# A change to a kernel

A Trainium2 kernel in raw Bass. Each change is traced through the code before it is run; then its result is given, and at the end why.

## The inputs

From the reference program:

~~~python
D_MODEL = 1024
BATCH = 1
SEQ = 256
DEPTH = 2
CHUNK = 64
EXPAND = 2
D_INNER = EXPAND * D_MODEL
POOL_WINDOWS = (2, 4, 8, 16)
N_POOL_GROUPS = len(POOL_WINDOWS)
POOL_GROUP = D_INNER // N_POOL_GROUPS
HGRN_HEAD_DIM = 128
HGRN_HEADS = D_INNER // HGRN_HEAD_DIM
N_MIXERS = 2
N_POOL_LAYERS = (DEPTH + 1) // 2
N_HGRN_LAYERS = DEPTH // 2
EPS = 1e-6
DEPTH_2 = 1
GRID_W = 64
CTX_LEN = 256
HEAD_DIM = 64
ATT_W = D_MODEL // 2
NA_HEADS = ATT_W // HEAD_DIM
NA_ROWS_MAX = 8
NA_COLS = 16
NA_QCOLS = 16
SG_W = D_MODEL // 4
SG_GROUPS = 4
SG_CHUNK = 128
CV_W = D_MODEL // 4
CV_GROUPS = 4
CV_KERNEL = 31
MIX_W = ATT_W + SG_W + CV_W
N_IN = 3 * ATT_W + 2 * SG_W + 2 * CV_W
D_FF = 256 * ((8 * D_MODEL // 3 + 255) // 256)
FFN_KERNEL = 3
NEG_INF = -1e30
_drawn_inputs = setup_inputs
def setup_inputs(seed=0):
    out = dict(first_inputs(seed))
    for name, value in second_inputs(seed + 1).items():
        if name != "x":
            out[name + "_2"] = value
    return out
def setup_inputs(seed=0):
    import zlib
    import numpy as np
    out = dict(_drawn_inputs(seed))
    spreads = {}
    factors = {'norm1_g_2': 5.311,
     'na_rpb_2': 8.0,
     'sg_norm_g_2': 8.0,
     'sg_norm_b_2': 24.314,
     'sg_b_2': 4.881,
     'cv_b_2': 64.0,
     'cv_norm_g_2': 57.764,
     'cv_norm_b_2': 180.524,
     'norm2_g_2': 3.556,
     'ffn_conv_b_2': 23.274}
    for name, (base, spread) in spreads.items():
        noise = np.random.default_rng([zlib.crc32(name.encode()), seed]).standard_normal(out[name].shape)
        drawn = base * np.exp(spread * noise) if base else spread * noise
        out[name] = __import__('jax').numpy.asarray(drawn.astype(out[name].dtype))
    for name, factor in factors.items():
        out[name] = (out[name] * factor).astype(out[name].dtype)
    return out
~~~

## The kernel

This version passes the check below. Parts that the changes do not touch are left out, as marked.

~~~python
from contextlib import ExitStack
import concourse.bass as bass
from concourse import mybir
P = 128
TOK = 256
D = 1024
KD = D // P
INNER = 2048
KI = INNER // P
HEADS = KI
ATT = 512
NA_HEADS = 8
# ... lines 13 to 34 left out
    def up(self, instruction, *key, by=1):
        instruction.then_inc(self.h, by)
        self.n += by
        if key:
            self.table[(self.name,) + key] = self.n
        return self.n
# ... lines 41 to 60 left out
class Unit:
    def __init__(self, parts, k0, c0):
        self.parts, self.k0, self.c0 = parts, k0, c0
        self.k, self.n = parts[0].shape[1], sum(p.shape[2] for p in parts)
        self.width = self.k * self.n
class Kernel:
# ... lines 67 to 71 left out
    def at(self, offset, name, shape, dt=F32):
        return self.nc.alloc_sbuf_tensor_at(name, [P] + shape, dt, offset=offset)
# ... lines 74 to 77 left out
        return (n * (1 if dt == U8 else 4) + 31) // 32 * 32
    def new(self, name, shape, dt=F32):
        t = self.at(self.top, name, shape, dt)
        self.top += self.size(shape, dt)
        assert self.top <= self.nc.sbuf_usable_end, (name, self.top)
        return t
    def memory(self):
        nc, new = self.nc, self.new
        self.top = (nc.sbuf_base + 63) // 64 * 64
        raw_at = self.top
        self.raw = [new(f"raw{j}", [UNIT]) for j in range(RAWS)]
        self.w_lo = [self.at(raw_at + j * UNIT * 4, f"w_lo{j}", [UNIT], F32R) for j in range(RAWS)]
        self.w_hi = [new(f"w_hi{j}", [UNIT], F32R) for j in range(RING)]
        self.x_tok = new("x_tok", [2, D])
# ... lines 92 to 97 stand in the diff
        self.sel = new("sel", [2, P])
        self.tables = [new(f"table{n}", [w]) for n, w in enumerate(self.TABLES)]
        self.s_pad = new("s_pad", [KD, 32])
        self.ada = new("ada", [3, 512])
        self.lb = new("lb", [4, KI])
        self.mask_diag = new("mask_diag", [P], U8)
        self.mask_level = new("mask_level", [7, 64], U8)
        self.rstd = new("rstd", [2, TOK])
        self.eps = new("eps", [2])
        self.nstat = new("nstat", [2, 8])
        self.stats = new("stats", [2, 8])
        self.soft = new("soft", [4, 4])
        self.hstat = new("hstat", [3, 2, 4])
        K, base = 1024, self.top
        def at(kb, name, shape, dt=F32):
            assert base + int(kb * K) + self.size(shape, dt) <= nc.sbuf_usable_end, name
            return self.at(base + int(kb * K), name, shape, dt)
# ... lines 115 to 163 left out
        self.QT = at(40, "QT", [4, TOK])
        self.WS = self.rstd[:, :, :].rearrange("p a (b q) -> p (a b) q", b=2)
        self.ada_raw += [at(74 + 8 * n, f"ada_raw{3 + n}", [UNIT]) for n in range(2)]
        self.EE = [self.at(x_at + 2 * n * K, f"EE{n}", [512]) for n in range(4)]
        self.PT = [self.at(x_at + (8 + 4 * n) * K, f"PT{n}", [4, TOK]) for n in range(2)]
        self.PT += [at(90 + 4 * n, f"PT{2 + n}", [4, TOK]) for n in range(2)]
        self.m_row = at(56, "m_row", [D])
        self.h_shift = at(60, "h_shift", [D])
        self.h_gain = at(64, "h_gain", [D])
        self.e_row = at(68, "e_row", [D])
        self.XN3 = at(16, "XN3", [2, D])
        self.last_row = at(24, "last_row", [D])
        self.GP = [at(28 + 2.25 * j, f"GP{j}", [2, TOK + 2]) for j in range(2)]
# ... lines 177 to 182 stand in the diff
        self.bias_dram = nc.dram_tensor("bias", (P, 2 * NA_HEADS * TOK), F32, kind="Internal").ap()
        bank = self.stack.enter_context
        self.acc = [bank(nc.psum_tensor(f"acc{b}", [P, 512], F32)) for b in range(4)]
        self.misc = [bank(nc.psum_tensor(f"misc{b}", [P, 512], F32)) for b in range(4)]
        def signal(name):
            return Signal(nc, self.stack, name, self.table)
        self.raw_in = [signal(f"raw_in{j}") for j in range(RAWS)]
        self.hi_done = signal("hi_done")
        self.lo_done = signal("lo_done")
        self.unit_over = signal("unit_over")
        self.tile_done = signal("tile_done")
        self.acc_free = [signal(f"acc_free{b}") for b in range(4)]
        self.V = signal("vector_step")
        self.A = signal("scalar_step")
# ... lines 197 to 200 left out
        self.gain_in = {n: signal(f"gain_in_{n}") for n in ("first", "out", "ctx", "final", "in2", "ffn", "end")}
# ... lines 202 to 212 left out
    def slabs(self):
# ... lines 214 to 219 left out
        self.unit, self.slab, self.tiles_of, self.last_of = [], [], {}, {}
        uses, t, turn = [0] * 4, 0, 0
        def slab(tiles, *units, banks=None):
            nonlocal t, turn
            u = len(self.slab)
            self.slab.append(list(range(len(self.unit), len(self.unit) + len(units))))
            self.unit += units
            self.tiles_of[u] = tiles_of(tiles, banks)
            return u
        def tiles_of(tiles, banks=None):
# ... lines 230 to 243 left out
        for g in range(4):
            slab(2, *by_k(pool_in, g * 512))
            slab(4, *by_column(pool_in, INNER + g * 512))
            grp = h["pool_w_grp"][0][g:g + 1].rearrange("a (k p) n -> p (a k) n", k=4)
            slab(4, *by_k(grp, 0))
        self.u_pool_out = slab(2, *by_k(pool_out, 0))
        slab(2, *by_k(pool_out, 512))
        self.u_query, self.u_forget, self.u_wide = [], [], []
        for p in range(PAIRS):
            if p == 0:
                values = by_k(hgrn_in, 2 * INNER)
                early = slab(0, values[0])
                self.u_query.append(slab(2, Unit([hgrn_in[:, :, 0:256]], 0, 0), banks=(0, 1)))
                self.u_forget.append(slab(2, Unit([hgrn_in[:, :, INNER:INNER + 256]], 0, 0), banks=(0, 1)))
                self.u_wide.append(slab(2, values[1], banks=(2, 3)))
                self.slab[self.u_wide[0]] = self.slab[early] + self.slab[self.u_wide[0]]
                turn = 0
            else:
                self.u_query.append(slab(2, *by_column(hgrn_in, p * 256, 256)))
                self.u_forget.append(slab(2, *by_column(hgrn_in, INNER + p * 256, 256)))
                self.u_wide.append(slab(2, *by_k(hgrn_in, (2 + p % 2) * INNER + p // 2 * 512)))
        out = [by_k(hgrn_out, c * 512) for c in range(2)]
        self.u_hgrn_out = slab(2, *out[0][0:3])
        slab(2, *out[1][0:3])
        for c in range(2):
            self.slab[self.u_hgrn_out + c] += self.slab[slab(0, out[c][3])]
        self.u_k = slab(8, *by_column(w_in2, 512))
        self.u_cv = slab(4, *by_column(w_in2, 2048))
        self.u_sg = slab(4, *by_column(w_in2, 1536))
        self.u_v = slab(4, *by_k(w_in2, 1024))
        self.u_q = slab(4, *by_column(w_in2, 0))
        self.s_banks, self.o_bank = [(turn + n) % 4 for n in (1, 2, 3)], turn % 4
        self.tiles_of["att"] = tiles_of(4, (self.o_bank,) * 4)
        self.u_out2 = slab(2, *by_k(w_out2, 0), banks=self.s_banks[0:2])
        slab(2, *by_k(w_out2, 512), banks=(self.s_banks[2], self.o_bank))
        self.u_up, self.u_down = [], []
        for i in range(12):
            if i < 11:
                self.u_up.append(slab(4, *[Unit([w_up[:, :, m * DFF + i * 256:m * DFF + i * 256 + 256]], 0, m * 256)
                                           for m in range(2)]))
            if i:
                self.u_down.append(slab(0, Unit([w_down[:, 2 * i - 2:2 * i, :]], 2 * i - 2, 0)))
        self.split = -1
    def first(self, u, n=0):
        return self.slab[u][n]
    def load(self, v):
        sp, s, j = self.nc.sync, self.unit[v], v % RAWS
# ... lines 291 to 297 left out
    def over(self, signal, v):
        self.table[("over", v)] = (signal.name, signal.n)
    def wait_over(self, eng, v):
        name, n = self.table.get(("over", v), ("tile_done", 1))
        eng.wait_ge((self.tile_done if name == "tile_done" else self.unit_over).h, n)
    def hi(self, v):
        if v >= len(self.unit):
            return
        act, j, w = self.nc.scalar, v % RAWS, self.unit[v].width
# ... lines 307 to 309 left out
        self.hi_done.up(act.activation(self.w_hi[v % RING][:, 0:w], self.raw[j][:, 0:w], ACT.Copy), v)
    def lo(self, v):
        if v >= len(self.unit):
            return
        dve, j, w = self.nc.vector, v % RAWS, self.unit[v].width
# ... lines 315 to 317 left out
    def unit_ready(self, v):
        if v > self.split:
            self.nc.tensor.wait_ge(self.lo_done.h, self.lo_done[v])
            self.split = v
    def weights(self, v):
        s = self.unit[v]
        return [w[:, 0:s.width].rearrange("p (k n) -> p k n", k=s.k)
                for w in (self.w_hi[v % RING], self.w_lo[v % RAWS])]
    def project(self, u, n, col, X, K, ready=None):
        pe, (xh, xl) = self.nc.tensor, X
        t, b, use = self.tiles_of[u][n]
        v = next(v for v in self.slab[u] if self.unit[v].c0 <= col < self.unit[v].c0 + self.unit[v].n)
        (wh, wl), c = self.weights(v), col - self.unit[v].c0
        self.unit_ready(v)
        if use:
            pe.wait_ge(self.acc_free[b].h, use)
        o = self.acc[b][:, 0:TOK]
        for k in range(K):
            if ready:
                ready(k)
# ... lines 338 to 343 stand in the diff
        pe, (xh, xl) = self.nc.tensor, X
        K = K or sum(self.unit[v].k for v in units)
        for v in units:
            s, (wh, wl) = self.unit[v], self.weights(v)
            first, last = s.k0 == 0, s.k0 + s.k == K
            self.unit_ready(v)
            for half, n in enumerate(tiles):
                t, b, use = self.tiles_of[u][n]
                if use and first:
                    pe.wait_ge(self.acc_free[b].h, use)
                o, ts, c = self.acc[b][:, 0:width], slice(half * P, half * P + P), col - s.c0
                for k in range(s.k):
                    if ready:
                        ready(half, s.k0 + k)
                    x, y = xh[:, s.k0 + k, ts], xl[:, s.k0 + k, ts]
                    end = last and k == s.k - 1
                    pe.matmul(o, x, wh[:, k, c:c + width], start=first and k == 0, stop=False)
                    pe.matmul(o, x, wl[:, k, c:c + width], start=False, stop=False)
                    m = pe.matmul(o, y, wh[:, k, c:c + width], start=False, stop=end)
                if last:
                    assert self.tile_done.up(m) == t
                    self.over(self.tile_done, v)
            if not last:
                self.unit_over.up(m)
                self.over(self.unit_over, v)
            if between:
                between(v)
    def complete(self, eng, u, n):
        t, b, _ = self.tiles_of[u][n]
        eng.wait_ge(self.tile_done.h, t)
        return b
    def freed(self, u, n, instruction):
        instruction.then_inc(self.acc_free[self.tiles_of[u][n][1]].h, 1)
    def wait_freed(self, eng, u, n):
        _, b, use = self.tiles_of[u][n]
        eng.wait_ge(self.acc_free[b].h, use + 1)
# ... lines 380 to 397 left out
        self.A.up(self.nc.scalar.activation(junk, src, ACT.Square, bias=0.0,
                                            accum_out=self.nstat[:, half, (c or 0):(c or 0) + 1]),
                  "square", name, half, c or 0)
    def dve_part(self, name, half):
        dve = self.nc.vector
        dve.wait_ge(self.A.h, self.A["square", name, half, 0])
        self.V.up(dve.tensor_scalar(self.nstat[:, half, 2:3], self.nstat[:, half, 0:1], 1.0 / D, EPS, ALU.mult,
                                    ALU.add), "part", name, half)
# ... lines 406 to 418 left out
    def dve_scale(self, name, half, src, dst, gain, shift=None, parts=2):
        dve, wide = self.nc.vector, D // parts
        for c in range(parts):
            f = slice(c * wide, c * wide + wide)
            n = self.V.up(dve.scalar_tensor_tensor(out=dst[:, half, f], in0=src[:, half, f],
                                                   scalar=self.nstat[:, half, 4:5], in1=gain[:, f],
                                                   op0=ALU.mult, op1=ALU.mult), "scaled", name, half, c)
            if shift is not None:
                dve.wait_ge(self.V.h, n)
                self.V.up(dve.tensor_tensor(dst[:, half, f], dst[:, half, f], shift[:, f], ALU.add),
# ... lines 429 to 444 left out
    def act_high(self, name, half, c, hi):
        act = self.nc.scalar
        act.wait_ge(self.T.h, self.T["turned", name, half, c])
        self.A.up(act.activation(hi[:, 4 * c:4 * c + 4, half * P:half * P + P], self.turned(name, half, c), ACT.Copy),
# ... lines 449 to 459 left out
    def both_ready(self, name):
        def wait(k):
            if k % 4 == 0:
                self.nc.tensor.wait_ge(self.V.h, self.V["xl", name, 1, k // 4])
        return wait
# ... lines 465 to 489 left out
    def pool_start(self):
# ... lines 491 to 494 left out
        G.up(pool.affine_select(out=ident[:, :], in_=ident[:, :], compare_op=ALU.not_equal, fill=1.0,
                                base=0, pattern=[[-1, P]], channel_multiplier=1), "ident")
# ... lines 497 to 499 left out
        for n in range(4):
            w = 2 << n
            for c0, c1 in ((0, 256), (256, 384)):
                bb = band[:, n, c0:c1]
                pool.wait_ge(G.h, m)
                t = G.up(pool.affine_select(out=bb, in_=bb, compare_op=ALU.is_ge, fill=0.0, base=0,
                                            pattern=[[1, c1 - c0]], channel_multiplier=-1))
                pool.wait_ge(G.h, t)
                G.up(pool.affine_select(out=bb, in_=bb, compare_op=ALU.is_ge, fill=0.0, base=w - 1,
                                        pattern=[[-1, c1 - c0]], channel_multiplier=1), "band")
# ... lines 510 to 525 left out
    def dve_start(self):
        dve, V = self.nc.vector, self.V
# ... lines 528 to 539 left out
        self.dve_low("x", 0, 0, self.XH, self.XL)
        self.dve_low("x", 0, 1, self.XH, self.XL)
        self.lo(0)
        self.dve_low("x", 1, 0, self.XH, self.XL)
        self.dve_low("x", 1, 1, self.XH, self.XL)
# ... lines 545 to 550 left out
        for n in range(4):
            f = V.up(dve.tensor_scalar(self.first_of[:, n, :], self.iota_i[:, :], float(2 << n), 0.5 ** (n + 1),
                                       ALU.min, ALU.mult))
# ... lines 554 to 557 left out
        f = V.up(dve.tensor_tensor(self.band[:, :, 0:16], self.band[:, :, 0:16], self.first_of[:, :, :], ALU.mult))
# ... lines 559 to 574 left out
    def dve_bounds(self):
        dve, V, lb = self.nc.vector, self.V, self.lb
        dve.wait_ge(self.A.h, self.A["bounds"])
        t = V.up(dve.tensor_tensor(lb[:, 2, :], lb[:, 0, :], lb[:, 1, :], ALU.add))
# ... lines 579 to 581 left out
        V.up(dve.tensor_tensor(lb[:, 3, :], lb[:, 0, :], lb[:, 2, :], ALU.mult))
        t = V.up(dve.tensor_tensor(lb[:, 1, :], lb[:, 1, :], lb[:, 2, :], ALU.mult))
        dve.wait_ge(V.h, t)
        t = V.up(dve.tensor_tensor(lb[:, 0, :], lb[:, 3, :], lb[:, 1, :], ALU.add))
# ... lines 586 to 588 left out
        V.up(dve.tensor_scalar(lb[:, 1, :], lb[:, 0, :], -1.0, 1.0, ALU.mult, ALU.add), "lb")
    def act_start(self):
        act, A = self.nc.scalar, self.A
# ... lines 592 to 597 left out
        self.act_high("x", 0, 0, self.XH)
        self.act_high("x", 0, 1, self.XH)
        self.hi(0)
        self.act_high("x", 1, 0, self.XH)
        self.act_high("x", 1, 1, self.XH)
# ... lines 603 to 646 left out
    def dve_ada(self, g):
# ... lines 648 to 650 left out
        self.V.up(dve.tensor_tensor(self.ada[:, g, :], self.misc[1][:, :], self.ada[:, g, :], ALU.add),
# ... lines 652 to 689 left out
    def pool_bias(self):
# ... lines 691 to 698 left out
        for a in range(2):
            for r in range(2):
                u = 4 + 4 * a + 2 * r
                pool.wait_ge(self.tile_done.h, self.tiles_of[u][0][0])
# ... lines 703 to 707 left out
                pool.wait_ge(self.tile_done.h, self.tiles_of[u + 1][0][0])
# ... lines 709 to 714 left out
    def pe_pool(self):
        pe, X = self.nc.tensor, (self.XH, self.XL)
        for g in range(4):
            u = 3 * g
            self.project_tokens(u, (0, 1), self.slab[u], 0, 512, X, self.half_ready("x") if g == 0 else None,
                                self.pe_between)
            for n in range(4):
                self.project(u + 1, n, n * P, X, KD)
# ... lines 723 to 739 left out
            for n in range(4):
                self.project(u + 2, n, n * P, (self.p_hi, self.p_lo), 4)
            self.pe_between(self.first(u + 2))
    def act_pool(self):
        act = self.nc.scalar
        for g in range(4):
# ... lines 746 to 749 left out
            for half in range(2):
                b = self.complete(act, u, half)
                self.freed(u, half, act.activation(self.v_tok[:, half, :], self.acc[b][:, :], ACT.Copy))
            self.hi(self.first(u, 1) + RING)
            for n in range(2):
                act.wait_ge(self.T.h, self.T["pooled", g, n])
                pt = self.misc[2 + n][:, :].rearrange("p (k t) -> p k t", k=2)
                if g:
                    act.wait_ge(self.tile_done.h, self.tiles_of[u - 1][3][0])
                self.A.up(act.activation(self.p_hi[:, 2 * n:2 * n + 2, :], pt, ACT.Copy), "p_hi", g, n)
            if g:
                act.wait_ge(self.V.h, self.V["m_lo", 4 * g - 1])
            for n in range(4):
                b = self.complete(act, u + 1, n)
                self.freed(u + 1, n, act.activation(self.sg[:, n, :], self.acc[b][:, 0:TOK], ACT.Silu, bias=0.0))
# ... lines 765 to 769 left out
            for n in range(4):
                self.wait_freed(act, u + 2, n)
                self.A.up(act.activation(self.MH[:, 4 * g + n, :], self.sg[:, n, :], ACT.Copy), "m_hi", 4 * g + n)
# ... lines 773 to 777 left out
        dve, V = self.nc.vector, self.V
# ... lines 779 to 900 left out
        dve, V, AT, misc = self.nc.vector, self.V, self.AT[h], self.misc
# ... lines 902 to 938 left out
        act, A = self.nc.scalar, self.A
# ... lines 940 to 953 left out
        dve, V = self.nc.vector, self.V
# ... lines 955 to 998 left out
        dve, V, QK, DD = self.nc.vector, self.V, self.QK[p % 2], self.DD
# ... lines 1000 to 1019 left out
    def pe_hgrn(self):
        X = (self.XH, self.XL)
# ... lines 1022 to 1048 left out
    def act_hgrn(self):
        act, A, acc = self.nc.scalar, self.A, self.acc
# ... lines 1051 to 1101 left out
        dve, V = self.nc.vector, self.V
# ... lines 1103 to 1246 left out
    def dve_out1(self):
# ... lines 1248 to 1278 left out
        dve.wait_ge(self.tile_done.h, self.tiles_of[u0 + 1][1][0])
# ... lines 1280 to 1282 left out
        for half in range(2):
            for c in range(2):
                self.dve_low("in2", half, c, self.XH, self.XL)
        self.lo(self.first(u0, 3) + RING)
        self.lo(self.first(u0 + 1, 3) + RING)
    def sp_second(self):
        sp, h = self.nc.sync, self.h
        sp.wait_ge(self.tile_done.h, self.tiles_of[self.u_hgrn_out + 1][1][0])
# ... lines 1291 to 1304 left out
        self.sp_stream(self.first(self.u_k) + 8, self.first(self.u_up[0]) + 1)
        for a in range(KD + 6, 3 * KD):
            self.ada_load(a)
        sp.wait_ge(self.tile_done.h, self.tiles_of["att"][3][0])
        self.gain_in["ffn"].up(sp.dma_start(self.h_gain[:, :], self.spread("norm2_g_2", 0, D, P)), "all", by=16)
        self.sp_stream(self.first(self.u_up[0]) + 1, self.first(self.u_up[0]) + 4)
        self.gain_in["end"].up(sp.dma_start(self.last_row[:, :], self.spread("final_norm_g_2", 0, D, P)), "all", by=16)
        self.sp_stream(self.first(self.u_up[0]) + 4, len(self.unit))
    def pe_in2(self):
        pe, X, HC = self.nc.tensor, (self.XH, self.XL), (self.HCH, self.HCL)
        k, cv, sg, v, q = self.u_k, self.u_cv, self.u_sg, self.u_v, self.u_q
        for n in range(4):
            self.project(k, n, n * P, HC, KD)
# ... lines 1318 to 1321 left out
        for n in range(4):
            self.project(k, 4 + n, n * P, X, KD, self.both_ready("in2") if n == 0 else None)
        for n in range(4):
            self.project(cv, n, n * P, X, KD)
# ... lines 1326 to 1329 left out
        for n in range(2):
            self.project(sg, n, n * P, X, KD)
        self.project_tokens(sg, (2, 3), self.slab[sg][1:], 256, 256, X)
        self.project_tokens(v, (0, 1), self.slab[v], 0, 512, X)
        self.project_tokens(v, (2, 3), self.slab[v], 0, 512, HC)
# ... lines 1335 to 1342 left out
        for n in range(4):
            self.project(q, n, n * P, X, KD)
    def act_in2(self):
        act, A, acc = self.nc.scalar, self.A, self.acc
        k, cv, sg, v, q = self.u_k, self.u_cv, self.u_sg, self.u_v, self.u_q
        for n in range(4, 8):
            b = self.complete(act, k, n)
            self.freed(k, n, act.activation(self.KT[:, n - 4, 0:TOK], acc[b][:, 0:TOK], ACT.Copy))
            if n in (5, 7):
                self.hi(self.first(k, n // 2 - 2) + RING)
        for f in range(2):
            b = self.complete(act, cv, 2 + f)
            self.freed(cv, 2 + f, act.activation(self.CA[:, f, :], acc[b][:, 0:TOK], ACT.Sigmoid, bias=0.0))
        for f in range(2):
            self.hi(self.first(cv, f) + RING)
        for n in range(2):
            b = self.complete(act, sg, n)
            self.freed(sg, n, act.activation(self.U[:, n, :], acc[b][:, 0:TOK], ACT.Gelu_apprx_tanh, bias=0.0))
        self.hi(self.first(sg, 0) + RING)
        for n in range(2):
            b = self.complete(act, sg, 2 + n)
            self.freed(sg, 2 + n, act.activation(self.VG[:, n, :], acc[b][:, 0:TOK], ACT.Gelu_apprx_tanh, bias=0.0))
# ... lines 1365 to 1369 left out
        for n in range(4):
            b = self.complete(act, v, n)
            self.freed(v, n, act.activation(self.VV[:, n, :], acc[b][:, :], ACT.Copy))
        for n in range(2):
            self.hi(self.first(v, n) + RING)
        for n in range(4):
            b = self.complete(act, q, n)
            self.freed(q, n, act.activation(self.QT[:, n, :], acc[b][:, 0:TOK], ACT.Copy, scale=0.125))
            if n == 1:
                act.wait_ge(self.V.h, self.V["gated2"])
                A.up(act.activation(self.MIXH[:, 4:6, :], self.U[:, :, :], ACT.Copy), "mix_gate")
                self.hi(self.first(q, 0) + RING)
        self.hi(self.first(q, 1) + RING)
    def conv_taps(self, k0, k1):
        dve, V, u = self.nc.vector, self.V, self.u_cv
        for k in range(k0, k1):
            for f in range(2):
                w, x = self.param("cv_w_2", 2 * k + f), self.CP[:, f, k:k + TOK]
                if k == 0:
                    self.wait_freed(dve, u, f)
                    V.up(dve.tensor_scalar(self.CA[:, f, :], x, w, self.param("cv_b_2", f), ALU.mult, ALU.add),
                         "tap", k, f)
                else:
                    dve.wait_ge(V.h, V["tap", k - 1, f])
                    V.up(dve.scalar_tensor_tensor(out=self.CA[:, f, :], in0=x, scalar=w, in1=self.CA[:, f, :],
                                                  op0=ALU.mult, op1=ALU.add), "tap", k, f)
    def dve_in2(self):
        dve, V, acc = self.nc.vector, self.V, self.acc
# ... lines 1398 to 1402 left out
        for f in range(2):
            self.wait_freed(dve, cv, 2 + f)
            dve.wait_ge(V.h, z)
            b = self.complete(dve, cv, f)
            self.freed(cv, f, dve.tensor_tensor(self.CP[:, f, 15:15 + TOK], acc[b][:, 0:TOK], self.CA[:, f, :],
                                                ALU.mult))
# ... lines 1409 to 1415 left out
        for n in range(2):
# ... lines 1417 to 1422 left out
            V.up(dve.tensor_scalar(st[:, n, 0:1], st[:, n, 7:8], EPS, None, ALU.add), "var", n)
        for n in range(2):
# ... lines 1425 to 1428 left out
            t = V.up(dve.tensor_scalar(VG, VG, st[:, n, 6:7], st[:, n, 2:3], ALU.subtract, ALU.mult))
            dve.wait_ge(V.h, t)
            t = V.up(dve.tensor_tensor(VG, VG, self.SR[:, 0, :], ALU.mult))
            dve.wait_ge(V.h, t)
            V.up(dve.tensor_tensor(VG, VG, self.SR[:, 1, :], ALU.add), "vg", n)
# ... lines 1434 to 1440 left out
        t = V.up(dve.tensor_tensor(mv, mv, view(self.BS, 0, (P, 2), (0, 2), (1, P)), ALU.add))
        dve.wait_ge(V.h, t)
        V.up(dve.tensor_tensor(uv, uv, mv, ALU.mult), "gated2")
# ... lines 1444 to 1451 left out
    def score_bank(self, s, e):
        banks = [self.misc[0]] + [self.acc[b] for b in self.s_banks]
# ... lines 1454 to 1472 left out
    def pe_values(self, j):
        pe = self.nc.tensor
        t, b, use = self.tiles_of["att"][j]
        pe.wait_ge(self.A.h, self.A["turned", 2 * j + 1, 1])
        pe.wait_ge(self.acc_free[b].h, use)
        if j == 0:
            pe.wait_ge(self.V.h, self.V["cv_var"])
        for k in range(4):
            for e in range(2):
                m = pe.matmul(self.acc[b][64 * e:64 * e + 64, 0:TOK],
                              self.VV[:, k, (2 * j + e) * 64:(2 * j + e) * 64 + 64], self.PT[j % 2 * 2 + e][:, k, :],
                              start=k == 0, stop=k == 3)
        assert self.tile_done.up(m, "att", j) == t
    def pe_group_sum(self, name, src):
        self.T.up(self.nc.tensor.matmul(self.acc[self.o_bank][:, :], self.block64[:, :], src, start=True, stop=True),
# ... lines 1488 to 1520 left out
    def act_turned(self, s):
        act, j, h = self.nc.scalar, s // 2, s % 2
        act.wait_ge(self.T.h, self.T["e_read", s])
        if j > 1 and h == 0:
            act.wait_ge(self.tile_done.h, self.tiles_of["att"][j - 2][0])
        for e in range(2):
            self.A.up(act.activation(self.PT[j % 2 * 2 + e][:, :, h * P:h * P + P],
                                     self.misc[2 + e][:, :].rearrange("p (k t) -> p k t", k=4), ACT.Copy),
                      "turned", s, e)
    def act_finish(self, j):
        act, (t, b, _) = self.nc.scalar, self.tiles_of["att"][j]
        act.wait_ge(self.tile_done.h, t)
        self.A.up(act.activation(self.MIXH[:, j, :], self.acc[b][:, 0:TOK], ACT.Copy), "mix", j)
    def act_attention(self):
        act, A = self.nc.scalar, self.A
# ... lines 1536 to 1548 left out
        A.up(act.activation(rsf, rsf, ACT.Sqrt, bias=self.eps[:, 0:1], scale=1.0 / 64), "cv_root")
# ... lines 1550 to 1553 left out
        A.up(act.activation(self.MIXH[:, 6:8, :], self.CA[:, :, :], ACT.Copy), "mix_conv")
    def dve_softmax(self, s):
        dve, V, j, h = self.nc.vector, self.V, s // 2, s % 2
        dve.wait_ge(self.T.h, self.T["scores", s])
        for e in range(2):
            bias = view(self.BIAS, (h * NA_HEADS + 2 * j + e) * TOK + TOK - 1, (-1, TOK))
            S, n = self.score_bank(s, e), s % 2 * 2 + e
            t = V.up(dve.tensor_tensor(S[:, 0:TOK], S[:, 0:TOK], bias, ALU.add))
            dve.wait_ge(V.h, t)
            V.up(dve.tensor_reduce(self.soft[:, n, 0:1], S[:, :], AX_X, ALU.max, negate=True), "max", s, e)
    def dve_normalize(self, s):
        dve, V = self.nc.vector, self.V
        for e in range(2):
# ... lines 1567 to 1570 left out
            V.up(dve.tensor_scalar(self.EE[n][:, :], self.EE[n][:, :], self.soft[:, n, 2:3], None, ALU.mult), "p", s, e)
    def dve_finish(self, j):
        dve, (t, b, use) = self.nc.vector, self.tiles_of["att"][j]
        dve.wait_ge(self.A.h, self.A["mix", j])
        dve.tensor_tensor(self.MIXL[:, j, :], self.acc[b][:, 0:TOK], self.MIXH[:, j, :].bitcast(F32),
                          ALU.subtract).then_inc(self.acc_free[b].h, 1)
    def dve_attention(self):
        dve, V, v = self.nc.vector, self.V, self.first(self.u_out2)
# ... lines 1579 to 1582 left out
        for s in range(self.STEPS):
# ... lines 1584 to 1586 left out
            if s == 1:
                dve.wait_ge(self.T.h, self.T["group", "mean"])
                V.up(dve.scalar_tensor_tensor(out=caf, in0=self.acc[self.o_bank][:, :], scalar=-1.0 / 64, in1=caf,
                                              op0=ALU.mult, op1=ALU.add), "cv_mean")
                self.dve_ada(1)
            if s == 2:
                dve.wait_ge(self.T.h, self.T["group", "square"])
                V.up(dve.tensor_copy(rsf, self.acc[self.o_bank][:, :]), "cv_var")
# ... lines 1595 to 1602 left out
        t = V.up(dve.tensor_tensor(caf, caf, rsf, ALU.mult))
        dve.wait_ge(V.h, t)
        for f in range(2):
            V.up(dve.tensor_scalar(self.CA[:, f, :], self.CA[:, f, :], self.param("cv_norm_g_2", f),
                                   self.param("cv_norm_b_2", f), ALU.mult, ALU.add), "cv_scaled")
# ... lines 1608 to 1611 left out
    def pe_out2_part(self, c, ks):
        pe, u = self.nc.tensor, self.u_out2 + c
        for half in range(2):
            t, b, use = self.tiles_of[u][half]
            o, ts = self.acc[b][:, :], slice(half * P, half * P + P)
            if ks[0] == 4:
                pe.wait_ge(self.acc_free[b].h, use)
            for k in ks:
                v = self.first(u, k // 4)
                (wh, wl), x, y = self.weights(v), self.MIXH[:, k, ts], self.MIXL[:, k, ts]
                self.unit_ready(v)
                if c == 0 and half == 0:
                    self.mix_ready(k)
                pe.matmul(o, x, wh[:, k % 4, :], start=k == 4, stop=False)
                pe.matmul(o, x, wl[:, k % 4, :], start=False, stop=False)
                m = pe.matmul(o, y, wh[:, k % 4, :], start=False, stop=k == 7)
                if k == 3 and half == 1:
                    self.unit_over.up(m)
                    self.over(self.unit_over, v)
            if ks[-1] == 7:
                assert self.tile_done.up(m) == t
                self.over(self.tile_done, self.first(u, 1))
    def mix_ready(self, k):
        pe = self.nc.tensor
        if k < 4:
            _, b, use = self.tiles_of["att"][k]
            pe.wait_ge(self.acc_free[b].h, use + 1)
        else:
            pe.wait_ge(self.V.h, self.V["mix_gate" if k < 6 else "mix_conv"])
    def pe_out2(self):
# ... lines 1642 to 1652 left out
        pe.wait_ge(self.A.h, self.A["shift", "ffn"])
        self.pe_rows("ffn_gain", 2, 0, range(4), range(4))
        self.pe_out2_part(1, (3, 6, 7))
        for half in range(2):
            for c in range(2):
                self.pe_turn("ffn", half, c, self.XN3)
    def act_out2(self):
        act, u0 = self.nc.scalar, self.u_out2
        act.wait_ge(self.tile_done.h, self.tiles_of["att"][3][0])
        act.wait_ge(self.T.h, self.T["rows", "mix"])
        for c in range(2):
            self.A.up(act.activation(self.m_row[:, c * 512:c * 512 + 512], self.misc[c][:, :], ACT.Copy), "m_row")
        for c in range(2):
            self.A.up(act.activation(self.h_shift[:, c * 512:c * 512 + 512], self.misc[2 + c][:, :], ACT.Copy),
                      "shift", "ffn")
        self.hi(self.first(u0, 0) + RING)
        for half in range(2):
            act.wait_ge(self.V.h, self.V["added", u0, half])
            self.act_square("ffn", half, self.x_tok[:, half, 0:512], self.XN3[:, half, 0:512], 0)
        self.hi(self.first(u0, 1) + RING)
        act.wait_ge(self.T.h, self.T["rows", "ffn_gain"])
        for c in range(2):
            self.A.up(act.activation(self.e_row[:, c * 512:c * 512 + 512], self.misc[2 + c][:, :], ACT.Copy), "e_row")
        self.A.up(act.activation(self.eps[:, 1:2], self.eps[:, 0:1], ACT.Sqrt, bias=0.0))
        for half in range(2):
            act.wait_ge(self.V.h, self.V["added", u0 + 1, half])
            self.act_square("ffn", half, self.x_tok[:, half, 512:D], self.XN3[:, half, 512:D], 1)
            self.act_root("ffn", half, 2)
        for half in range(2):
            for c in range(2):
                self.act_high("ffn", half, c, self.XH)
        self.hi(self.first(u0 + 1, 0) + RING)
        self.hi(self.first(u0 + 1, 1) + RING)
    def add_scaled(self, u, half, c):
        dve, V, f = self.nc.vector, self.V, slice(c * 512, c * 512 + 512)
        b = self.complete(dve, u, half)
        ins = dve.tensor_tensor(self.Y[:, half, f], self.acc[b][:, :], self.m_row[:, f], ALU.mult)
        self.freed(u, half, ins)
        self.wait_freed(dve, u, half)
        V.up(dve.tensor_tensor(self.x_tok[:, half, f], self.Y[:, half, f], self.x_tok[:, half, f], ALU.add),
             "added", u, half)
    def dve_out2(self):
        dve, V, u0 = self.nc.vector, self.V, self.u_out2
        self.lo(self.first(u0, 0) + RING)
        for j in range(2):
            V.up(dve.memset(self.GP[j][:, :, :], 0.0), "gp")
        dve.wait_ge(self.A.h, self.A["m_row"])
        for half in range(2):
            self.add_scaled(u0, half, 0)
            self.dve_part("ffn", half)
        self.dve_gain_rows("ffn", self.h_gain, 0)
        for half in range(2):
            self.add_scaled(u0 + 1, half, 1)
        for half in range(2):
            self.dve_root("ffn", half)
            self.dve_scale("ffn", half, self.x_tok, self.XN3, self.h_gain, self.h_shift)
        for half in range(2):
            for c in range(2):
                self.dve_low("ffn", half, c, self.XH, self.XL)
        for n in (1, 2, 3):
# ... lines 1713 to 1720 stand in the diff
        self.unit_ready(v)
        pe.wait_ge(self.V.h, self.V["f_lo", i])
        for half in range(2):
            ts = slice(half * P, half * P + P)
            for c in range(2):
                o, f = self.misc[2 * half + c][:, :], slice(c * 512, c * 512 + 512)
                for k in range(2):
                    pe.matmul(o, xh[:, k, ts], wh[:, k, f], start=i == 0 and k == 0, stop=False)
                    pe.matmul(o, xh[:, k, ts], wl[:, k, f], start=False, stop=False)
                    m = pe.matmul(o, xl[:, k, ts], wh[:, k, f], start=False, stop=i == 10 and k == 1)
                if i == 10:
                    self.T.up(m, "down", half, c)
        if i < 10:
            self.unit_over.up(m, "down", i)
            self.over(self.unit_over, v)
    def pe_ffn(self):
        self.pe_up(0)
        for i in range(1, 11):
            self.pe_up(i)
            self.pe_down(i - 1)
        self.pe_down(10)
    def act_ffn(self):
        act, A, acc = self.nc.scalar, self.A, self.acc
        act.wait_ge(self.V.h, self.V["gp"])
        for i in range(11):
            u, GP, GC = self.u_up[i], self.GP[i % 2], self.GC[i % 2]
            for f in range(2):
# ... lines 1748 to 1761 stand in the diff
            if i:
                self.hi(self.first(self.u_down[i - 1]) + RING)
    def dve_ffn(self):
        dve, V, acc = self.nc.vector, self.V, self.acc
        for i in range(11):
            u, GP, GC = self.u_up[i], self.GP[i % 2], self.GC[i % 2]
            if i > 1:
                dve.wait_ge(V.h, V["f_lo", i - 2])
            for tap in range(3):
                for f in range(2):
# ... lines 1772 to 1777 stand in the diff
                    else:
                        dve.wait_ge(V.h, V["ffn_tap", i, tap - 1, f])
                        V.up(dve.scalar_tensor_tensor(out=GC[:, f, :], in0=GP[:, f, tap:tap + TOK], scalar=w,
                                                      in1=GC[:, f, :], op0=ALU.mult, op1=ALU.add),
# ... lines 1782 to 1790 stand in the diff
                                   ALU.subtract), "f_lo", i)
            if i:
                self.lo(self.first(self.u_down[i - 1]) + RING)
    def act_end(self):
        act = self.nc.scalar
        self.A.up(act.activation(self.eps[:, 1:2], self.eps[:, 0:1], ACT.Sqrt, bias=0.0))
        for half in range(2):
            for c in range(2):
                act.wait_ge(self.V.h, self.V["last", half, c])
                self.act_square("end", half, self.x_tok[:, half, c * 512:c * 512 + 512], self.XN3[:, half, c * 512:c * 512 + 512], c)
            self.act_root("end", half, 2)
    def dve_end(self):
        dve, V = self.nc.vector, self.V
        dve.wait_ge(self.gain_in["end"].h, self.gain_in["end"]["all"])
        for half in range(2):
            for c in range(2):
                f = slice(c * 512, c * 512 + 512)
                dve.wait_ge(self.T.h, self.T["down", half, c])
                t = V.up(dve.tensor_tensor(self.Y[:, half, f], self.misc[2 * half + c][:, :], self.e_row[:, f], ALU.mult))
                dve.wait_ge(V.h, t)
                V.up(dve.tensor_tensor(self.x_tok[:, half, f], self.Y[:, half, f], self.x_tok[:, half, f], ALU.add),
# ... lines 1812 to 1895 left out
~~~

## The check

Each version is built for the chip and then run in the instruction-level simulator with its race detector on. The run must end, and the outputs must be finite and agree with the reference within bounds. A version can fail by a data race, a semaphore race, a deadlock, NaN or inf, wrong values, a read of memory that it has not written, or a refusal by the build. The simulator fills memory that was never written with NaN and refuses most reads of bytes that still belong to an earlier tile.

## Change 1, to the kernel above

~~~diff
--- before.py
+++ after.py
@@ -92,6 +92,7 @@
         x_at = self.top
         self.XH = new("XH", [KD, TOK], F32R)
         self.XL = new("XL", [KD, TOK], F32R)
+        self.X2 = self.at(x_at, "X2", [2, KD, TOK], F32R)
         self.ident = new("ident", [P])
         self.ones = new("ones", [P])
         self.block64 = new("block64", [P])
@@ -177,6 +178,7 @@
         self.GC = [at(33 + 2 * j, f"GC{j}", [2, TOK]) for j in range(2)]
         self.FH = [at(37 + 2 * j, f"FH{j}", [2, TOK], F32R) for j in range(2)]
         self.FL = [at(41 + 2 * j, f"FL{j}", [2, TOK], F32R) for j in range(2)]
+        self.UU = [at(56 + 2 * j, f"UU{j}", [2, TOK]) for j in range(2)]
         self.Y = at(46, "Y", [2, D])
         self.OT = at(16, "OT", [2, D])
         self.scratch = nc.dram_tensor("rpb_padded", (NA_HEADS * 15, P), F32, kind="Internal").ap()
@@ -338,6 +340,26 @@
             pe.matmul(o, wh[:, k, c:c + P], xh[:, k, :], start=k == 0, stop=False)
             pe.matmul(o, wh[:, k, c:c + P], xl[:, k, :], start=False, stop=False)
             m = pe.matmul(o, wl[:, k, c:c + P], xh[:, k, :], start=False, stop=k == K - 1)
+        assert self.tile_done.up(m) == t
+        self.over(self.tile_done, v)
+    def project_wide(self, u, n, col, ready=None):
+        pe, (t, b, use) = self.nc.tensor, self.tiles_of[u][n]
+        v = next(v for v in self.slab[u] if self.unit[v].c0 <= col < self.unit[v].c0 + self.unit[v].n)
+        (wh, wl), c = self.weights(v), col - self.unit[v].c0
+        self.unit_ready(v)
+        if use:
+            pe.wait_ge(self.acc_free[b].h, use)
+        o, low = self.acc[b][:, :].rearrange("p (a t) -> p a t", a=2), self.acc[b][:, 0:TOK]
+        for k in range(KD):
+            if ready:
+                ready(k)
+            both = self.X2[:, :, k, :]
+            if k < KD - 1:
+                pe.matmul(o, wh[:, k, c:c + P], both, start=k == 0, stop=False)
+                pe.matmul(low, wl[:, k, c:c + P], self.XH[:, k, :], start=False, stop=False)
+            else:
+                pe.matmul(low, wl[:, k, c:c + P], self.XH[:, k, :], start=False, stop=False)
+                m = pe.matmul(o, wh[:, k, c:c + P], both, start=False, stop=True)
         assert self.tile_done.up(m) == t
         self.over(self.tile_done, v)
     def project_tokens(self, u, tiles, units, col, width, X, ready=None, between=None, K=None):
@@ -1713,8 +1735,7 @@
             self.lo(self.first(u0) + n + RING)
     def pe_up(self, i):
         for n in range(4):
-            self.project(self.u_up[i], n, n * P, (self.XH, self.XL), KD,
-                         self.both_ready("ffn") if i == 0 and n == 0 else None)
+            self.project_wide(self.u_up[i], n, n * P, self.both_ready("ffn") if i == 0 and n == 0 else None)
     def pe_down(self, i):
         pe, v = self.nc.tensor, self.first(self.u_down[i])
         (wh, wl), xh, xl = self.weights(v), self.FH[i % 2], self.FL[i % 2]
@@ -1748,14 +1769,18 @@
                 b = self.complete(act, u, f)
                 if i > 1:
                     act.wait_ge(self.V.h, self.V["ffn_tap", i - 2, 2, f])
-                self.freed(u, f, act.activation(GP[:, f, 1:1 + TOK], acc[b][:, 0:TOK], ACT.Copy))
+                A.up(act.activation(GP[:, f, 1:1 + TOK], acc[b][:, 0:TOK], ACT.Copy), "gp", i, f)
             self.hi(self.first(u, 0) + RING)
             for f in range(2):
                 act.wait_ge(self.V.h, self.V["ffn_tap", i, 2, f])
                 A.up(act.activation(GC[:, f, :], GC[:, f, :], ACT.Silu, bias=0.0), "ffn_silu", i, f)
             self.hi(self.first(u, 1) + RING)
             for f in range(2):
-                self.wait_freed(act, u, 2 + f)
+                b = self.complete(act, u, 2 + f)
+                if i > 1:
+                    act.wait_ge(self.V.h, self.V["ffn_rest", i - 2, f])
+                A.up(act.activation(self.UU[i % 2][:, f, :], acc[b][:, TOK:2 * TOK], ACT.Copy), "rest", i, f)
+            act.wait_ge(self.V.h, self.V["ffn_rest", i, 1])
             if i > 1:
                 act.wait_ge(self.unit_over.h, self.unit_over["down", i - 2])
             A.up(act.activation(self.FH[i % 2][:, :, :], GC[:, :, :], ACT.Copy), "f_hi", i)
@@ -1772,6 +1797,9 @@
                     k = 2 * i + f
                     w = self.param("ffn_conv_w_2", KF * tap + k)
                     if tap == 0:
+                        dve.wait_ge(self.A.h, self.A["gp", i, f])
+                        gp = GP[:, f, 1:1 + TOK]
+                        self.freed(u, f, dve.tensor_tensor(gp, gp, acc[self.tiles_of[u][f][1]][:, TOK:2 * TOK], ALU.add))
                         self.wait_freed(dve, u, f)
                         V.up(dve.tensor_scalar(GC[:, f, :], GP[:, f, 0:TOK], w, self.param("ffn_conv_b_2", k),
                                                ALU.mult, ALU.add), "ffn_tap", i, tap, f)
@@ -1782,9 +1810,12 @@
                              "ffn_tap", i, tap, f)
             self.lo(self.first(u, 0) + RING)
             for f in range(2):
+                dve.wait_ge(self.A.h, self.A["rest", i, f])
+                uu = self.UU[i % 2][:, f, :]
+                self.freed(u, 2 + f, dve.tensor_tensor(uu, uu, acc[self.tiles_of[u][2 + f][1]][:, 0:TOK], ALU.add))
+                self.wait_freed(dve, u, 2 + f)
                 dve.wait_ge(self.A.h, self.A["ffn_silu", i, f])
-                b = self.complete(dve, u, 2 + f)
-                self.freed(u, 2 + f, dve.tensor_tensor(GC[:, f, :], GC[:, f, :], acc[b][:, 0:TOK], ALU.mult))
+                V.up(dve.tensor_tensor(GC[:, f, :], GC[:, f, :], uu, ALU.mult), "ffn_rest", i, f)
             self.lo(self.first(u, 1) + RING)
             dve.wait_ge(self.A.h, self.A["f_hi", i])
             V.up(dve.tensor_tensor(self.FL[i % 2][:, :, :], GC[:, :, :], self.FH[i % 2][:, :, :].bitcast(F32),
~~~

### Trace

1. The hunks, in order.
 - `memory`: `X2` [2, KD, TOK] F32R is laid at `x_at`, over `XH` and `XL`.
 - `UU[0..1]`, [2, TOK] F32 each, at 56 and 58 KiB above `base`.
 - `project_wide`: a new PE routine that uses all 512 columns of an `acc` bank, with `tile_done` and `acc_free`.
 - `pe_up`: calls `project_wide` in place of `project`.
 - `act_ffn`: copies of tiles 0 and 1 now signal `A["gp"]` instead of freeing the bank; tiles 2 and 3 are copied to `UU`; two `wait_freed` calls go, and waits on `V["ffn_rest"]` come.
 - `dve_ffn`, tap 0: waits on `A["gp"]`, adds the upper half of the bank, frees it.
 - `dve_ffn`, product: waits on `A["rest"]`, adds the lower half to `UU`, frees the bank, multiplies, signals `ffn_rest`.

2. Does `X2` cover the right bytes? `XH` is 8·256·4 = 8192 bytes, a multiple of 32, so `XL` begins at `x_at + 8192`. `X2[:, 0]` is `XH`, and `X2[:, 1]` starts 2048 elements later, at `XL`. The name `X2` is never written, but `act_high` writes the bytes through `XH` and `dve_low` through `XL`, both F32R. The dtype matches, and `EE` and `PT` already share this region by address. The new read therefore finds written F32R values.

3. Are those values ready? The call for i = 0, n = 0 passes `both_ready("ffn")`. At k = 0 it waits on `V["xl", "ffn", 1, 0]`, at k = 4 on `V["xl", "ffn", 1, 1]`. `dve_low` runs as (0,0), (0,1), (1,0), (1,1) on one queue, so the first value also covers half 0. The k = 0 read touches `XL[:, 0, :]` of both halves, all inside that. `XH` must be complete before the low part is formed from it; the body of `dve_low` is left out, but the same wait guarded both halves of `XH` and `XL` in `project`. Later tiles follow in PE order.

4. Is the matmul legal and its sum right? Moving operand `both` is [128, 2, 256], 512 columns; the output is 512 fp32, 2 KiB, one bank, which the Trainium skill's PSUM page gives as the limit for a matmul. The step of 2048 elements is an element step inside a partition. At k = 0, `start=True` clears the bank and overwrites both halves; then `low` accumulates onto columns 0..255, whose bits are set. At k = 3 both instructions accumulate. At k = 7 `low` precedes the wide one, which carries `stop=True` over all columns. Low half: Σ wh·xh + wl·xh; high half: Σ wh·xl. Their sum is what `project` produced in one half. `m` is the last matmul, and MATMULs complete in program order, so `tile_done` covers `low` too.

5. Columns and units: col = 0 and 128 fall in the unit with c0 = 0; 256 and 384 in the one with c0 = 256. `over` is recorded for each, so weight recycling keeps its markers.

6. Is `acc_free` still incremented once per tile? For f = 0, 1 the ACT copy no longer increments; the DVE add in tap 0 does, once. For 2+f the DVE add does, once; the product no longer does. PE's count `use` remains exact. With four tiles per slab, each bank gets one increment per i, at i = 0, 5 and 10 alike, and PE's next tile on the bank waits for it.

7. Tiles 0 and 1. ACT waits `tile_done`, for i > 1 also `V["ffn_tap", i-2, 2, f]`, and copies columns 0..255 into `GP[:, f, 1:257]`. DVE waits `A["gp", i, f]`, then adds columns 256..511. ACT and DVE thus read the bank one after the other, so no collision. One PSUM and one SBUF input are allowed on the VectorE. `freed` is followed by `wait_freed(dve, u, f)` before tap 0 reads `GP`, so the DVE read-after-write is fenced. Taps 1 and 2 wait on `ffn_tap` of the previous tap. The zero borders from `memset` are at columns 0 and 257 and are not rewritten; ACT waits `V["gp"]` before its first write. At i = 2 the ACT rewrite of `GP[0]` waits for tap 2 of i = 0, which follows every other use of that f, the new add included.

8. Who owns bytes 56..60 KiB before `UU`? The printed owner is `m_row`, 4096 bytes, exactly `UU[0]` plus `UU[1]`. `add_scaled` reads it last for `u0 + 1`, half 1, and DVE waits on that through `wait_freed`. The `ffn` scaling, turning and `xl` signals follow. The first `UU` write at i = 0 waits `tile_done` of tile 2, and PE reached that only after the `xl` waits. `h_shift` starts at 60, `Y` spans 46..54. The final stage uses `e_row` at 68. Some placements in lines 115 to 163 are not printed; `m_row` already overwrote this range before the FFN.

9. Tiles 2 and 3. ACT waits the tile, copies columns 256..511 into `UU[i % 2]`, and signals `rest`. DVE waits it, adds columns 0..255, frees the bank, waits for its own increment, waits `ffn_silu`, multiplies into `GC`. At i = 2 ACT waits `V["ffn_rest", 0, f]`, after which `UU[0]` slice f is no longer read. At i = 10 it waits on i = 8.

10. Does `f_hi` still see the product? The removed `wait_freed` pair is replaced by `V["ffn_rest", i, 1]`. The f = 0 product is an earlier `V` increment on the FIFO DVE queue, so this value covers both. `f_lo` waits `f_hi`. The `GC` reuse at i + 2 waits `f_lo`.

11. Can the engines lock? ACT at iteration i: gp 0, gp 1, `hi`, silu 0, silu 1, `hi(first(u,1) + RING)`, rest 0, rest 1, wait `ffn_rest i,1`. DVE: taps, `lo`, wait rest 0, product, wait rest 1, product. ACT issues both `rest` before its wait, so that pair closes. A new edge is that freeing tiles 2 and 3 now sits behind the second `hi`. Its slot in `w_hi` belonged to `first(u,1)`, whose end is `tile_done` of tile 3 of the same i, which needs frees only from i − 1. Its load reuses a raw slot whose earlier unit is RAWS back; if RAWS ≥ RING that unit is no later than `first(u,1)`. The constants and the `hi`/`load` waits are left out, so this part cannot be finished; nothing printed shows a cycle.

12. Cross-engine lookups such as `A["gp", i, f]` and `V["ffn_rest", i-2, f]` use keys that are recorded with the same tuples. `V["gp"]` and `A["gp", …]` differ by signal name.

13. Forecast: no fault was found. The riskiest new access is the DVE read of the bank half beside ACT's copy, closed by `dve.wait_ge(self.A.h, self.A["gp", i, f])` and its `rest` twin; what remains open is the unseen weight-ring waits. The expectation is a pass.

Verdict before the run: it passes the check (chance of passing: 84 in 100).

### Result

The version read memory that it had not written, or went out of bounds.

~~~text
RuntimeError: Attempt to read data for sbuf tensor X2_66 (id: 23) accessed memory that's potentially conflicting with
  - XH_64 (line 73, 
~~~

## Trying a fix

The message, cut after `XH_64 (line 73,`, reports a read through `X2_66` of bytes that still belong to `XH_64`; line 73 belongs to `XH` and is the allocation in `at`. `act_high` writes the high part through `XH`, `dve_low` the low part through `XL`, but `both = self.X2[:, :, k, :]` reads through `X2`, which nothing writes. The added `self.X2 = self.at(x_at, ...)` created that third owner. Step 2 took matching bytes for enough; `EE` and `PT` are read under their own names. The repair must write and read the FFN input through one tensor. Views of `X2` passed to the "ffn" calls do so, and `low` must read such a view too. Replacing `XH` and `XL` everywhere would also work but reach unprinted users. `UU` is written and read as itself.

~~~diff
--- before.py
+++ after.py
@@ -94,4 +94,5 @@
         self.XL = new("XL", [KD, TOK], F32R)
         self.X2 = self.at(x_at, "X2", [2, KD, TOK], F32R)
+        self.X2H, self.X2L = self.X2[:, 0, :, :], self.X2[:, 1, :, :]
         self.ident = new("ident", [P])
         self.ones = new("ones", [P])
@@ -357,7 +358,7 @@
             if k < KD - 1:
                 pe.matmul(o, wh[:, k, c:c + P], both, start=k == 0, stop=False)
-                pe.matmul(low, wl[:, k, c:c + P], self.XH[:, k, :], start=False, stop=False)
+                pe.matmul(low, wl[:, k, c:c + P], self.X2H[:, k, :], start=False, stop=False)
             else:
-                pe.matmul(low, wl[:, k, c:c + P], self.XH[:, k, :], start=False, stop=False)
+                pe.matmul(low, wl[:, k, c:c + P], self.X2H[:, k, :], start=False, stop=False)
                 m = pe.matmul(o, wh[:, k, c:c + P], both, start=False, stop=True)
         assert self.tile_done.up(m) == t
@@ -1703,5 +1704,5 @@
         for half in range(2):
             for c in range(2):
-                self.act_high("ffn", half, c, self.XH)
+                self.act_high("ffn", half, c, self.X2H)
         self.hi(self.first(u0 + 1, 0) + RING)
         self.hi(self.first(u0 + 1, 1) + RING)
@@ -1731,5 +1732,5 @@
         for half in range(2):
             for c in range(2):
-                self.dve_low("ffn", half, c, self.XH, self.XL)
+                self.dve_low("ffn", half, c, self.X2H, self.X2L)
         for n in (1, 2, 3):
             self.lo(self.first(u0) + n + RING)
~~~

All printed FFN writes and reads of this region now go through `X2`, so no read should meet bytes of `XH` or `XL`. Addresses, space total and semaphore counts stay the same, and attention's `EE` and `PT` are finished before these writes. The risks are unprinted lines of `dve_low` that may need a tensor rather than a view, and the unseen weight-ring waits, which the stopped run may have hidden. A pass is likely. Chance of passing: 84 in 100.

The patched version passed the check.

The run confirms that writing and reading the FFN input through `X2` satisfies the check; the patched version was not run on a chip. The patch only quiets the check: addresses, order and sums stay the same, and nothing of the change is given up. The printed code shows no other place to mend.

## Why change 1 failed

The rule is the check's: most reads of bytes that still belong to an earlier tile are refused, and ownership goes by the allocated tensor, not by address. Before the change `project` read each part under the name that had written it. On a chip the old read would find the same bytes, ordered by the `both_ready` waits: only the checker objects, though no chip run is shown. That the `xl` signals also cover the writes of the high part rests on the body of `dve_low`, which is left out.

The trace in hindsight. Step 2 went wrong. It noted that "The name `X2` is never written", then closed with "The new read therefore finds written F32R values". It leaned on `EE` and `PT`, which "already share this region by address". Those are no precedent: the printed code writes `PT` through `PT` in `act_turned` before `pe_values` reads it, and `dve_normalize` rewrites `EE` under its own name. `PT` replaces the old contents, and so presumably does `EE`, whose first write is not printed; `X2` expected to inherit them.

The check's sentence about bytes that belong to an earlier tile, set beside the two `new` lines and the `at` line, would have shown it.

Step 13's "no fault was found" and its expectation of a pass rest on step 2 and fall with it. The riskiest new access was the read through `X2`, not the DVE read of the bank half. The weight-ring waits that step 11 left open did no harm in the run of the patched version.

To carry over. When a change allocates a new tensor over existing ones to read them as one operand, check that the bytes were last written through that same tensor or a view of it; matching address, dtype and waits does not satisfy this simulator.
